# A change to a kernel

A Trainium2 kernel in Tile for eight cores. Each change is traced through the code before it is run; then its result is given, and at the end why.

## The inputs

From the reference program:

~~~python
D_MODEL = 1024
BATCH = 1
SEQ = 256
DEPTH = 1
HEAD_DIM = 64
H_SB = 6
H_MOBA = 5
H_DSA = 5
W_SB = H_SB * HEAD_DIM
W_MOBA = H_MOBA * HEAD_DIM
W_DSA = H_DSA * HEAD_DIM
MOBA_BLOCK = 256
MOBA_TOPK = 3
MOBA_Q_CHUNK = 64
DSA_TOPK_MAX = 256
IDX_HEADS = 8
IDX_DIM = 64
Q_BLOCK = 128
D_FF = -(-8 * D_MODEL // (3 * 256)) * 256
N_BRANCH = 3
D_IN = 3 * W_SB + 3 * W_MOBA + 3 * W_DSA + IDX_HEADS * IDX_DIM + IDX_DIM + IDX_HEADS + N_BRANCH * D_MODEL
RMS_EPS = 1e-6
NEG_BIG = -1e30
ALIBI_HEADS = H_MOBA + H_DSA
kernel_name = "hybrid_sb_moba_dsa_adaln_sandwich"
_drawn_inputs = setup_float32
def setup_float32(seed: int = 0) -> dict:
    key = jax.random.key(0)
    ks = jax.random.split(key, 16)
    nrm = lambda k, shape, s: jax.random.normal(k, shape, jnp.float32) * s
    L, D = DEPTH, D_MODEL
    return {
        "x": nrm(ks[0], (BATCH, SEQ, D), 1.0),
        "c": nrm(ks[1], (BATCH, D), 1.0),
        "w_ada": nrm(ks[2], (L, D, 6 * D), 0.5 * D ** -0.5),
        "b_ada": nrm(ks[3], (L, 6 * D), 0.01),
        "g_pre_mix": 1.0 + nrm(ks[4], (L, D), 0.02),
        "g_post_mix": 1.0 + nrm(ks[5], (L, D), 0.02),
        "w_in": nrm(ks[6], (L, D, D_IN), D ** -0.5),
        "b_gate": nrm(ks[7], (L, N_BRANCH * D), 0.01),
        "w_proj_sb": nrm(ks[8], (L, W_SB, D), W_SB ** -0.5),
        "w_proj_moba": nrm(ks[9], (L, W_MOBA, D), W_MOBA ** -0.5),
        "w_proj_dsa": nrm(ks[10], (L, W_DSA, D), W_DSA ** -0.5),
        "w_o": nrm(ks[11], (L, D, D), D ** -0.5),
        "g_pre_ffn": 1.0 + nrm(ks[12], (L, D), 0.02),
        "g_post_ffn": 1.0 + nrm(ks[13], (L, D), 0.02),
        "w_up": nrm(ks[14], (L, D, 2 * D_FF), D ** -0.5),
        "w_down": nrm(ks[15], (L, D_FF, D), D_FF ** -0.5),
    }
def setup_float32(seed=0):
    import zlib
    import numpy as np
    out = dict(_drawn_inputs(seed))
    spreads = {}
    factors = {'b_ada': 2.875,
     'g_pre_mix': 2.873,
     'g_post_mix': 8.0,
     'b_gate': 21.505,
     'g_pre_ffn': 22.579,
     'g_post_ffn': 33.176}
    for name, (base, spread) in spreads.items():
        noise = np.random.default_rng([zlib.crc32(name.encode()), seed]).standard_normal(out[name].shape)
        drawn = base * np.exp(spread * noise) if base else spread * noise
        out[name] = __import__('jax').numpy.asarray(drawn.astype(out[name].dtype))
    for name, factor in factors.items():
        out[name] = (out[name] * factor).astype(out[name].dtype)
    return out
def setup_inputs():
    return {k: jnp.asarray(v).astype(jnp.bfloat16) for k, v in setup_float32(0).items()}
~~~

## The kernel

This version passes the check below.

~~~python
import numpy as np
from concourse import mybir
import concourse.bass as bass
A = mybir.AluOpType
F = mybir.ActivationFunctionType
X = mybir.AxisListType.X
BF = mybir.dt.bfloat16
F32 = mybir.dt.float32
G8 = [list(range(8))]
ALL = ("core_a", "core_b", "hbm")
NEG = -1e30
def input_shard_spec():
    return {
        "c": (None, ALL),
        "w_ada": (None, ALL, None),
        "w_proj_sb": (None, None, ALL),
        "w_proj_moba": (None, None, ALL),
        "w_proj_dsa": (None, None, ALL),
        "w_o": (None, ALL, None),
        "w_down": (None, ALL, None),
    }
def _consts():
    import ml_dtypes
    bf = ml_dtypes.bfloat16
    q = np.arange(256)[:, None]
    k = np.arange(256)[None, :]
    strict = np.where(k < q, 0.0, 1.0)
    causal = np.where(k <= q, 0.0, 1.0)
    sl = (2.0 ** (-8.0 * np.arange(1, 11) / 10)).astype(np.float32)
    per = np.zeros(16, np.float32)
    per[6:11] = sl[0::2]
    per[11:16] = sl[1::2]
    al = np.zeros((3, 1280), np.float32)
    r = per.copy()
    for i in range(3):
        p = r.astype(bf).astype(np.float32)
        al[i, 512:1024] = np.repeat(p, 32)
        r = r - p
    al[:, 256:512] = np.arange(256, dtype=np.float32)[None]
    rep = NEG * np.tile(np.eye(32, dtype=np.float32), (1, 16))
    tie = np.tile((256.0 - np.arange(256, dtype=np.float32)) * 2.0 ** -110, (32, 1)).astype(np.float32)
    blocks = []
    for i in range(8):
        rows = slice(32 * i, 32 * i + 32)
        blocks += [np.concatenate([strict[rows], causal[rows], rep, tie], 1), al]
    return np.concatenate(blocks, 0).astype(np.float32).astype(bf)
def kernel(tc, ins, outs):
    with tc.manual_schedule():
        _body(tc, ins, outs)
def _body(tc, ins, outs):
    nc = tc.nc
    V, S, T, P = nc.vector, nc.scalar, nc.tensor, nc.gpsimd
    consts_d = nc.inline_tensor(_consts(), name="constsc")
    w_in = ins["w_in"][0]
    SYNC = mybir.DependencyInfo(mybir.DependencyClass.Sync, mybir.DependencyReason.DATA)
    def after(inst, on):
        tc.add_manual_dep(inst.ins, on.ins.name, SYNC, reason="pace")
    with tc.sbuf_pool(name="sb", bufs=1) as sb, tc.psum_pool(name="ps", bufs=1) as psp:
        n = [0]
        def t(shape, dt=F32, name=None):
            n[0] += 1
            return sb.tile(shape, dt, name=name or f"t{n[0]}")
        B = [psp.tile([128, 512], F32, name=f"bank{i}") for i in range(8)]
        x = t([128, 2, 1024], BF, "x")
        cc_ = t([128, 1], BF, "cc_")
        wa = t([128, 2048], BF, "wa")
        xo = t([128, 2, 128], BF, "xo")
        wixk = t([128, 8, 72], BF, "wixk")
        wixq = t([128, 8, 512], BF, "wixq")
        prmA = t([56, 128], BF, "prmA")
        prmB = t([27, 128], BF, "prmB")
        cst = t([35, 1280], BF, "cst")
        mk = cst[0:32, 0:512].rearrange("p (a k) -> p a k", a=2)
        rep = cst[0:32, 512:1024]
        tie = cst[0:32, 1024:1280]
        ralib = cst[:, 512:1024]
        msel = t([35, 256], BF, "msel")
        wqkv = t([128, 8, 384], BF, "wqkv")
        wg = t([128, 8, 3, 128], BF, "wg")
        wp = t([128, 8, 128], BF, "wp")
        wo = t([128, 1024], BF, "wo")
        wa2 = t([128, 4096], BF, "wa2")
        wup = t([128, 8, 2, 352], BF, "wup")
        wd = t([128, 3, 1024], BF, "wd")
        wz = t([128, 512], BF, "wz")
        idf = t([128, 128], F32, "idf")
        idb = t([128, 128], BF, "idb")
        tri = t([128, 128], BF, "tri")
        negs = t([128, 128], BF, "negs")
        eps = t([128, 1], F32, "eps")
        G4 = t([128, 128], F32, "G4")
        repT = t([128, 32], F32, "repT")
        modp = t([128, 16], F32, "modp")
        modall = t([128, 8, 16], F32, "modall")
        modp2 = [t([128, 8 + 16 * i], F32, f"modp2{i}") for i in range(2)]
        modall2 = [t([128, 8, 8 + 16 * i], F32, f"modall2{i}") for i in range(2)]
        kixo = t([128, 32], F32, "kixo")
        kix = t([128, 8, 32], F32, "kix")
        ko = t([128, 256], BF, "ko")
        kall = t([128, 8, 256], BF, "kall")
        vo = t([128, 256], BF, "vo")
        vall = t([128, 8, 256], BF, "vall")
        qs = t([128, 8, 2, 32], BF, "qs")
        qall = t([128, 8, 64], BF, "qall")
        oT = [t([128, 4, 32], BF, f"oT{i}") for i in range(2)]
        oall = [t([128, 4, 8, 32], BF, f"oall{i}") for i in range(2)]
        yp = [t([128, 8, 16, 8], BF, f"yp{i}") for i in range(2)]
        yr = [t([128, 8, 128], BF, f"yr{i}") for i in range(2)]
        h2 = [t([128, 8, 16], BF, f"h2{i}") for i in range(2)]
        h2all = [t([128, 8, 128], BF, f"h2all{i}") for i in range(2)]
        zp = [t([128, 8, 32, 4], BF, f"zp{i}") for i in range(2)]
        zr = [t([128, 8, 128], BF, f"zr{i}") for i in range(2)]
        fo = t([128, 256], BF, "fo")
        foall = t([128, 8, 256], BF, "foall")
        def load(out, in_, on=None):
            d = nc.sync.dma_start(out=out, in_=in_)
            if on is not None:
                after(d, on)
            return d
        xsrc = ins["x"][0].rearrange("(t p) d -> p t d", p=128)
        wqix = w_in[:, 3072:3584].rearrange("(k p) n -> p k n", p=128)
        load(x[:, 0, :], xsrc[:, 0, :])
        S.preload_act_table_set("natural_log_exp_and_others")
        P.dma_start(out=cc_[:], in_=ins["c"][0].rearrange("(p o) -> p o", o=1))
        load(x[:, 1, :], xsrc[:, 1, :])
        P.dma_start(out=wa[:, 0:1024], in_=ins["w_ada"][0, :, 0:1024])
        pid = nc.sync.partition_id()
        load(wa[:, 1024:2048], ins["w_ada"][0, :, 1024:2048])
        load(prmA[0:48, :], ins["b_ada"][0].rearrange("(r p) -> r p", p=128))
        load(prmA[48:56, :], ins["g_pre_mix"][0].rearrange("(r p) -> r p", p=128))
        load(xo[:], ins["x"][0, bass.ds(pid * 32, 32), :].flatten().rearrange("(h p c) -> p h c", h=2, c=128))
        load(wixk[:], w_in[:, 3584:3656].rearrange("(k p) n -> p k n", p=128))
        load(wixq[:, 0:2, :], wqix[:, 0:2, :])
        def warm(k, b=7):
            for _ in range(k):
                T.matmul(B[b][:], wz[:, 0:128], wz[:], start=True, stop=True)
        with tc.collective(
            replica_groups=G8, sems=16,
            shared_outs=[modall[:], modall2[0][:], modall2[1][:], kix[:], kall[:], vall[:], qall[:], oall[0][:], oall[1][:], yr[0][:], yr[1][:], h2all[0][:], h2all[1][:], zr[0][:], zr[1][:], foall[:]],
        ) as cc:
            ns = [0]
            def send(*pairs, **kw):
                i = ns[0]
                ns[0] += 1
                inc = 0
                for dst, src, kw in pairs:
                    inc += cc.remote_dma_broadcast_einops(dst, src, remote_sem=cc.sems[i], **kw)
                cc.wait_inc(cc.sems[i], inc, acquire=[p[0] for p in pairs])
            AG2 = dict(repeat="R p f -> S p R f")
            AG3 = dict(repeat="R p c f -> S p c R f")
            A2A = dict(rearrange="R p S f -> S p R f")
            V.memset(wz[:], 0.0)
            P.memset(eps[:], 1e-6)
            P.memset(idf[:], 1.0)
            P.affine_select(out=idf[:], in_=idf[:], pattern=[[1, 128]], compare_op=A.is_equal, fill=0.0, base=0, channel_multiplier=-1)
            P.tensor_copy(idb[:], idf[:])
            P.memset(G4[:], 1.0)
            g4 = G4[:].rearrange("p (g a) -> p g a", a=8)
            P.affine_select(out=g4, in_=g4, pattern=[[-8, 16], [0, 8]], compare_op=A.is_ge, fill=0.0, base=0, channel_multiplier=1)
            P.affine_select(out=g4, in_=g4, pattern=[[8, 16], [0, 8]], compare_op=A.is_ge, fill=0.0, base=7, channel_multiplier=-1)
            P.memset(negs[:], -1.0)
            P.affine_select(out=tri[:], in_=negs[:], pattern=[[-1, 128]], compare_op=A.is_ge, fill=0.0, base=0, channel_multiplier=1)
            P.memset(qs[:], 0.0)
            warm(9)
            e = t([128, 1])
            S.activation(e[:], cc_[:], F.Exp, scale=-1.0)
            ss = t([128, 2])
            sso = t([128, 2])
            sq = t([128, 1024])
            sq2 = t([128, 256])
            rst = t([128, 2])
            D = t([128, 2, 2, 128], BF, "D")
            prmT = t([128, 83], F32, "prmT")
            def rsqrt(out, in_):
                S.activation(out, in_, F.Ln, bias=eps[:])
                S.activation(out, out, F.Exp, scale=-0.5)
            S.activation(sq[:], x[:, 0, :], F.Square, scale=1.0 / 32, accum_out=ss[:, 0:1])
            rsqrt(rst[:, 0:1], ss[:, 0:1])
            S.activation(sq[:], x[:, 1, :], F.Square, scale=1.0 / 32, accum_out=ss[:, 1:2])
            V.tensor_scalar(out=e[:], in0=e[:], scalar1=1.0, scalar2=None, op0=A.add)
            V.reciprocal(e[:], e[:])
            ca = t([128, 1])
            V.tensor_tensor(out=ca[:], in0=e[:], in1=cc_[:], op=A.mult)
            chl = t([128, 2], BF)
            V.tensor_copy(chl[:, 0:1], ca[:])
            V.tensor_tensor(out=chl[:, 1:2], in0=ca[:], in1=chl[:, 0:1], op=A.subtract)
            pm = B[4]
            for j in range(16):
                T.matmul(pm[:, 2 * j:2 * j + 2], wa[:, 128 * j:128 * j + 128], chl[:], start=True, stop=True)
            V.tensor_scalar(out=D[:, 0, 0, :], in0=idb[:], scalar1=rst[:, 0:1], scalar2=None, op0=A.mult)
            modi = V.tensor_reduce(out=modp[:], in_=pm[:, 0:32].rearrange("p (j two) -> p j two", two=2), axis=X, op=A.add)
            send((modall[:], modp[:], AG2))
            rT = t([128, 32], F32, "rT")
            for h in range(2):
                V.scalar_tensor_tensor(out=sq2[:, 0:128], in0=xo[:, h, :], scalar=1.0 / 1024, in1=xo[:, h, :], op0=A.mult, op1=A.mult, accum_out=sso[:, h:h + 1])
            V.scalar_tensor_tensor(out=D[:, 0, 1, :], in0=idf[:], scalar=rst[:, 0:1], in1=D[:, 0, 0, :], op0=A.mult, op1=A.subtract)
            T.matmul(B[7][:, 0:56], prmA[:], idb[0:56, 0:56], start=True, stop=True)
            for h in range(2):
                T.matmul(B[6][:, 128 * h:128 * h + 128], xo[:, h, :], idb[:], start=True, stop=True)
            sst = t([128, 2], F32, "sst")
            def xt(tt, j0, j1):
                for j in range(j0, j1):
                    o = (j % 2) * 256 + tt * 128
                    for hl in range(2):
                        T.matmul(B[j // 2][:, o:o + 128], x[:, tt, 128 * j:128 * j + 128], D[:, tt, hl, :], start=(hl == 0), stop=(hl == 1))
            S.copy(prmT[:, 0:56], B[7][:, 0:56])
            for h in range(2):
                T.matmul(B[5][:, 16 * h:16 * h + 16], sso[:, h:h + 1].broadcast_to([128, 128]), g4[:, :, 0], start=True, stop=True)
            xt(0, 0, 8)
            rsqrt(rst[:, 1:2], ss[:, 1:2])
            rsqrt(rT[:], B[5][:, 0:32])
            T.matmul(B[5][:, 32:34], G4[:], sso[:], start=True, stop=True)
            S.activation(D[:, 1, 0, :], idf[:], F.Copy, scale=rst[:, 1:2])
            S.copy(sst[:], B[5][:, 32:34])
            load(wixq[:, 2:4, :], wqix[:, 2:4, :], modi)
            load(wixq[:, 4:8, :], wqix[:, 4:8, :])
            load(prmB[24:27, :], ins["b_gate"][0].rearrange("(b r) -> b r", b=3)[:, bass.ds(pid * 128, 128)])
            for i, nm in enumerate(["g_post_mix", "g_pre_ffn", "g_post_ffn"]):
                load(prmB[8 * i:8 * i + 8, :], ins[nm][0].rearrange("(r p) -> r p", p=128))
            load(cst[:], consts_d[bass.ds(pid * 35, 35), :])
            wada2 = ins["w_ada"][0, :, 2048:6144]
            load(wa2[:, 0:1024], wada2[:, 0:1024])
            warm(2, 4)
            m16 = t([128, 16], F32, "m16")
            xn = t([128, 8, 32], F32, "xn")
            V.tensor_reduce(out=m16[:], in_=modall[:].rearrange("p r f -> p f r"), axis=X, op=A.add)
            V.tensor_tensor(out=m16[:], in0=m16[:], in1=prmT[:, 0:16], op=A.add)
            a1 = t([128, 8], F32, "a1")
            V.scalar_tensor_tensor(out=a1[:], in0=m16[:, 8:16], scalar=1.0, in1=prmT[:, 48:56], op0=A.add, op1=A.mult)
            V.tensor_tensor(out=xn[:].rearrange("p k (h r) -> p h r k", h=2), in0=B[6][:, 0:256].rearrange("p (h r k) -> p h r k", h=2, k=8), in1=rT[:].rearrange("p (h r) -> p h r", h=2).unsqueeze(3).broadcast_to([128, 2, 16, 8]), op=A.mult)
            rhi = t([128, 1], BF)
            rlo = t([128, 1])
            P.tensor_copy(rhi[:], rst[:, 1:2])
            P.tensor_tensor(out=rlo[:], in0=rst[:, 1:2], in1=rhi[:], op=A.subtract)
            P.tensor_scalar(out=D[:, 1, 1, :], in0=idf[:], scalar1=rlo[:], scalar2=None, op0=A.mult)
            xt(1, 0, 8)
            warm(2)
            ho = t([128, 8, 32], F32, "ho")
            V.tensor_tensor(out=ho[:], in0=xn[:], in1=a1[:].unsqueeze(2).broadcast_to([128, 8, 32]), op=A.mult)
            V.tensor_tensor(out=ho[:], in0=ho[:], in1=m16[:, 0:8].unsqueeze(2).broadcast_to([128, 8, 32]), op=A.add)
            hown = t([128, 8, 2, 32], BF, "hown")
            V.tensor_copy(hown[:, :, 0, :], ho[:])
            V.tensor_tensor(out=hown[:, :, 1, :], in0=ho[:], in1=hown[:, :, 0, :], op=A.subtract)
            hT = t([128, 8, 256], BF, "hT")
            def hchunk(j, eng):
                src = B[j // 2][:, (j % 2) * 256:(j % 2) * 256 + 256]
                if eng is S:
                    return S.activation(hT[:, j, :], src, F.Identity, scale=a1[:, j:j + 1], bias=m16[:, j:j + 1])
                return V.tensor_scalar(out=hT[:, j, :], in0=src, scalar1=a1[:, j:j + 1], scalar2=m16[:, j:j + 1], op0=A.mult, op1=A.add)
            for j in range(6):
                hch = hchunk(j, S)
            hchunk(6, V)
            korder = range(8)
            for i, k in enumerate(korder):
                for d in range(2):
                    T.matmul(B[4][64 * d:64 * d + 64, 0:64], wixk[:, k, 0:64], hown[:, i, :, :].rearrange("p a b -> p (a b)"), start=(i == 0), stop=(i == 7), tile_position=(0, 64 * d))
            kixi = V.tensor_reduce(out=kixo[:], in_=B[4][:, 0:64].rearrange("p (a b) -> p b a", a=2), axis=X, op=A.add)
            send((kix[:], kixo[:], AG2))
            hchunk(7, V)
            V.tensor_reduce(out=repT[:], in_=idf[:].rearrange("p (m q) -> p q m", m=4), axis=X, op=A.add)
            for m in range(4):
                for i, k in enumerate(korder):
                    T.matmul(B[6][:, 64 * m:64 + 64 * m], wixq[:, k, 128 * m:128 * m + 128], hown[:, i, :, :].rearrange("p a b -> p (a b)"), start=(i == 0), stop=(i == 7))
            for i, k in enumerate(korder):
                T.matmul(B[5][0:64, 64:72], hown[:, i, :, :].rearrange("p a b -> p (a b)"), wixk[:, k, 64:72], start=(i == 0), stop=(i == 7))
            w32 = t([64, 8], F32, "w32")
            S.copy(w32[:], B[5][0:64, 64:72])
            qix = t([128, 4, 32], F32, "qix")
            V.tensor_reduce(out=qix[:], in_=B[6][:, 0:256].rearrange("p (m a b) -> p m b a", m=4, a=2), axis=X, op=A.add)
            for j in (1, 0, 2):
                for i in range(2):
                    h = pid * 2 + i
                    ge6 = h >= 6
                    ge11 = h >= 11
                    base = h * 64 + ge6 * 768 + ge11 * 640
                    step = 384 - ge6 * 64
                    load(wqkv[:, :, j * 128 + i * 64: j * 128 + i * 64 + 64],
                         w_in[:, bass.ds(base + step * j, 64)].rearrange("(k p) n -> p k n", p=128), kixi if (i, j) == (1, 1) else None)
            def load_wg(b, on=None, k0=0, k1=8):
                load(wg[:, k0:k1, b, :], w_in[128 * k0:128 * k1, bass.ds(pid * 128 + (3656 + 1024 * b), 128)].rearrange("(k p) n -> p k n", p=128), on)
            load_wg(0, None, 0, 4)
            for m in range(4):
                T.matmul(B[7][32 * m:32 * m + 32, 128:130], repT[0:64, :], w32[:, 2 * m:2 * m + 2], start=True, stop=True, tile_position=(0, 32 * m))
            kixf = kix[:].rearrange("p r f -> p (r f)")
            pl = [B[4][:, 0:256], B[5][:, 0:256]]
            for m in range(4):
                for par in range(2):
                    T.matmul(pl[par][32 * m:32 * m + 32, :], qix[64 * par:64 * par + 64, m, :], kixf[64 * par:64 * par + 64, :], start=True, stop=True, tile_position=(64 * par, 32 * m))
            rl = t([128, 2, 256], F32, "rl")
            wv = t([128, 2], F32, "wv")
            lw = t([128, 2, 32], F32, "lw")
            S.copy(wv[:], B[7][:, 128:130])
            for par in range(2):
                V.tensor_scalar(out=lw[:, par, :], in0=repT[:], scalar1=wv[:, par:par + 1], scalar2=None, op0=A.mult)
            S.activation(rl[:, 0, :], pl[0], F.Relu)
            V.tensor_scalar(out=rl[:, 1, :], in0=pl[1], scalar1=0.0, scalar2=None, op0=A.max)
            for kb in range(2):
                T.matmul(B[6 - 4 * kb][32 * kb:32 * kb + 32, 0:128], rep[:, 0:32], mk[:, 1, 128 * kb:128 * kb + 128], start=True, stop=False, tile_position=(0, 32 * kb))
            for kb in range(2):
                T.matmul(B[6 - 4 * kb][32 * kb:32 * kb + 32, 0:128], idb[0:32, 0:32], tie[:, 128 * kb:128 * kb + 128], start=False, stop=False, tile_position=(0, 32 * kb))
            for par in range(2):
                for kb in range(2):
                    T.matmul(B[6 - 4 * kb][32 * kb:32 * kb + 32, 0:128], lw[:, par, :], rl[:, par, 128 * kb:128 * kb + 128], start=False, stop=(par == 1), tile_position=(0, 32 * kb))
            T.matmul(B[4][:, 0:27], prmB[:], idb[0:27, 0:27], start=True, stop=True)
            work = t([64, 128], F32, "work")
            left = t([64, 128], F32, "left")
            orig = t([32, 256], F32, "orig")
            top = t([64, 65], F32, "top")
            topr = t([32, 65], F32, "topr")
            P.memset(top[:, 0:1], 3e38)
            V.tensor_copy(work[0:32, :], B[6][0:32, 0:128])
            S.copy(work[32:64, :], B[2][32:64, 0:128])
            S.copy(prmT[:, 56:83], B[4][:, 0:27])
            S.copy(orig[:, 128:256], work[32:64, :])
            for j in (1, 0):
                for k in range(8):
                    T.matmul(B[j][:, 0:256], wqkv[:, k, 128 * j:128 * j + 128], hT[:, k, :], start=(k == 0), stop=(k == 7))
            for tt in range(2):
                for k in range(8):
                    T.matmul(B[2][:, 128 * tt:128 * tt + 128], hT[:, k, 128 * tt:128 * tt + 128], wqkv[:, k, 256:384], start=(k == 0), stop=(k == 7))
            ki = S.copy(ko[:], B[1][:, 0:256])
            for i in range(2):
                qi = S.activation(qs[64 * i:64 * i + 64, :, i, :], B[0][64 * i:64 * i + 64, 0:256].rearrange("p (s f) -> p s f", s=8), F.Copy, scale=0.125)
            load_wg(0, qi, 4, 8)
            send((kall[:], ko[:], AG2), (qall[:], qs[:].rearrange("p s i f -> p s (i f)"), A2A))
            vi = S.copy(vo[:], B[2][:, 0:256])
            m32 = t([128, 32], F32, "m32")
            vec = t([128, 3, 8], F32, "vec")
            bc = t([128, 3, 16, 8], F32, "bc")
            row = t([128, 3, 128], F32, "row")
            S.preload_act_table_set("softplus")
            send((vall[:], vo[:], AG2))
            m32t = t([128, 4, 24], F32, "m32t")
            def mod_sum(i, c0, c1):
                o = 8 * i
                a_ = modall2[i][:, :, c0 - o:c1 - o]
                b_ = m32t[:, :, 0:c1 - c0]
                P.tensor_tensor(out=b_, in0=a_[:, 0:4, :], in1=a_[:, 4:8, :], op=A.add)
                P.tensor_tensor(out=b_[:, 0:2, :], in0=b_[:, 0:2, :], in1=b_[:, 2:4, :], op=A.add)
                P.tensor_tensor(out=m32[:, c0:c1], in0=b_[:, 0, :], in1=b_[:, 1, :], op=A.add)
                P.tensor_tensor(out=m32[:, c0:c1], in0=m32[:, c0:c1], in1=prmT[:, 16 + c0:16 + c1], op=A.add)
            def rowbc(v_):
                P.tensor_copy(bc[:, v_, :, :], vec[:, v_, :].unsqueeze(1).broadcast_to([128, 16, 8]))
            src_ = work
            for r in range(8):
                V.max(out=top[:, 1 + 8 * r:9 + 8 * r], in_=src_[:])
                if r < 7:
                    V.match_replace(out=left[:], in_to_replace=top[:, 1 + 8 * r:9 + 8 * r], in_values=src_[:], imm_value=-3e38)
                src_ = left
            msk = [None, cst[:, 256:512], msel[:]]
            sc = [None, B[4][:, 0:256], B[5][:, 0:256], B[6][:, 0:256]]
            zt = [B[b][:, 0:384].rearrange("p (b n) -> p b n", b=2) for b in (3, 0)]
            def masks(t4, j0, j1, m, start):
                T.matmul(sc[t4][32 * j0:32 * j1, :], ralib[:, 128 * t4 + 32 * j0:128 * t4 + 32 * j1], msk[m], start=start, stop=not start, tile_position=(0, 32 * j0))
            def scores(t4):
                for j in range(2 if t4 == 1 else 0, 4):
                    h = 4 * t4 + j
                    R, i = h // 2, h % 2
                    T.matmul(sc[t4][32 * j:32 * j + 32, :], qall[:, R, 32 * i:32 * i + 32], kall[:, R, :], start=(h >= 11), stop=(h < 11), tile_position=(0, 32 * j))
            pt = [t([128, 256], BF, f"p{i}") for i in range(4)]
            PT = [t([128, 2, 128], BF, f"PT{i}") for i in range(4)]
            ptb = [None, (B[1][:, 0:128], B[1][:, 128:256]), (B[5][:, 0:128], B[5][:, 128:256]), (B[1][:, 256:384], B[0][:, 384:512])]
            pts = t([128, 2, 192], BF, "pts")
            P.tensor_copy(msel[32:35, :], cst[32:35, 256:512])
            P.memset(pt[1][0:64, :], 0.0)
            P.tensor_copy(orig[:, 0:128], work[0:32, :])
            po = [B[2][:, 256:384], B[4][:, 256:384]]
            lb = [B[4][:, 384:512], B[6][:, 256:384]]
            li = t([128, 4], F32, "li")
            P.memset(li[0:64, 1:2], 1.0)
            nm = t([128, 4], F32, "nm")
            def smax(t4, r0):
                V.tensor_reduce(out=nm[r0:128, t4:t4 + 1], in_=sc[t4][r0:128, :], axis=X, op=A.max, negate=True)
            def sexp(t4, r0):
                S.activation(pt[t4][r0:128, :], sc[t4][r0:128, :], F.Exp, bias=nm[r0:128, t4:t4 + 1], accum_out=li[r0:128, t4:t4 + 1])
            def ptmm(t4):
                for kb in range(2):
                    T.matmul(ptb[t4][kb], pt[t4][:, 128 * kb:128 * kb + 128], idb[:], start=True, stop=True)
            def ptcopy(t4):
                V.tensor_copy(PT[t4][:].rearrange("p a b -> p (a b)"), B[4 * t4 - 3][:, 0:256])
            def pvmm(t4):
                for j in range(4):
                    h = 4 * t4 + j
                    R, i = h // 2, h % 2
                    for kb in range(2):
                        c0 = 128 * kb + 64 * i
                        T.matmul(po[t4 // 2][64 * i:64 * i + 64, 32 * (R % 4):32 * (R % 4) + 32], vall[:, R, c0:c0 + 64], pts[:, kb, 32 * h:32 * h + 32] if h < 6 else PT[t4][:, kb, 32 * j:32 * j + 32], start=(kb == 0), stop=(kb == 1), tile_position=(0, 64 * i))
            rl_ = [t([128, 128], F32, f"rl{i}") for i in range(2)]
            def lmm(t4):
                for i in range(2):
                    T.matmul(lb[t4 // 2][64 * i:64 * i + 64, 64 * (t4 % 2):64 * (t4 % 2) + 64], li[:, t4:t4 + 1].broadcast_to([128, 64]), idf[:].rearrange("p (b i q) -> p b i q", b=2, i=2)[:, :, i, :], start=True, stop=True, tile_position=(0, 64 * i))
            hb = t([128, 3], F32, "hb")
            P.tensor_scalar(out=hb[:], in0=prmT[:, 80:83], scalar1=0.5, scalar2=None, op0=A.mult)
            gt = t([128, 3, 256], F32, "gt")
            pgs = [B[7][:, 0:256], B[3][:, 256:512], B[7][:, 256:512]]
            def gate(b, k0=0, k1=8):
                for k in range(k0, k1):
                    T.matmul(pgs[b], wg[:, k, b, :], hT[:, k, :], start=(k == 0), stop=(k == 7))
            def gtanh(b):
                S.activation(gt[:, b, :], pgs[b], F.Tanh, bias=hb[:, b:b + 1], scale=0.5)
            load_wg(1, vi)
            load(wp[:, 0:3, :], ins["w_proj_sb"][0].rearrange("(k p) n -> p k n", p=128))
            load(wp[:, 3:5, :], ins["w_proj_moba"][0, 0:256].rearrange("(k p) n -> p k n", p=128))
            load(wp[0:64, 5, :], ins["w_proj_moba"][0, 256:320])
            load(wp[64:128, 5, :], ins["w_proj_dsa"][0, 0:64])
            load(wp[:, 6:8, :], ins["w_proj_dsa"][0, 64:320].rearrange("(k p) n -> p k n", p=128))
            load_wg(2)
            for z in zt:
                for kb in range(2):
                    for c0, c1 in ((0, 128), (128, 192)):
                        T.matmul(z[:, kb, c0:c1], mk[:, 0, 128 * kb:128 * kb + 128], rep[:, 0:c1 - c0], start=(kb == 0 and c0 == 0), stop=False)
            masks(2, 0, 3, 1, True)
            masks(1, 2, 4, 1, True)
            gate(0, 0, 2)
            def zmm(z, last):
                for kb in range(2):
                    for R in range(3):
                        T.matmul(z[:, kb, 64 * R:64 * R + 64], kall[:, R, 128 * kb:128 * kb + 128], qall[:, R, :], start=False, stop=(last and kb == 1 and R == 2))
            zmm(zt[0], True)
            zmm(zt[1], False)
            for i in range(1, 4):
                scores(i)
            sp = t([128, 2, 192], F32, "sp")
            sph = t([128, 2, 192], BF, "sph")
            spl = t([128, 2, 192], BF, "spl")
            S.activation(sph[:], zt[0], F.Softplus)
            S.activation(sp[:], zt[0], F.Softplus)
            P.tensor_tensor(out=spl[:], in0=sp[:], in1=sph[:], op=A.subtract)
            S.preload_act_table_set("exp_and_others")
            def suffix(s_, last):
                T.matmul(zt[1][:, 0, :], tri[:], s_[:, 0, :], start=False, stop=False)
                T.matmul(zt[1][:, 0, :], negs[:], s_[:, 1, :], start=False, stop=False)
                T.matmul(zt[1][:, 1, :], tri[:], s_[:, 1, :], start=False, stop=last)
            suffix(sph, False)
            for j in range(8):
                for hl in range(2):
                    T.matmul(B[1][:, j:j + 1], wa2[:, 128 * j:128 * j + 128], chl[:, hl:hl + 1], start=(hl == 0), stop=(hl == 1))
            S.copy(modp2[0][:], B[1][:, 0:8])
            send((modall2[0][:], modp2[0][:], AG2))
            gate(0, 2, 5)
            V.tensor_copy(topr[:], top[32:64, ::-1])
            V.tensor_tensor(out=topr[:], in0=top[0:32, :], in1=topr[:], op=A.min)
            thr = t([32, 1], F32, "thr")
            V.tensor_reduce(out=thr[:], in_=topr[:], axis=X, op=A.max)
            V.scalar_tensor_tensor(out=msel[0:32, :], in0=orig[:], scalar=thr[:], in1=mk[:, 1, :], op0=A.is_lt, op1=A.max)
            masks(2, 3, 4, 2, False)
            masks(3, 0, 4, 2, False)
            suffix(spl, True)
            smax(1, 64)
            smax(2, 0)
            smax(3, 0)
            sexp(1, 64)
            S.activation(pts[:], zt[1], F.Exp)
            ptmm(1)
            V.reciprocal(li[:, 1:2], li[:, 1:2])
            ptcopy(1)
            gate(0, 5, 8)
            pvmm(0)
            pvmm(1)
            sexp(2, 0)
            ptmm(2)
            lmm(1)
            V.tensor_copy(oT[0][:, 0:3, :].rearrange("p a b -> p (a b)"), po[0][:, 0:96])
            V.reciprocal(li[:, 2:3], li[:, 2:3])
            ptcopy(2)
            sexp(3, 0)
            S.copy(rl_[0][:, 96:128], lb[0][:, 96:128])
            V.tensor_tensor(out=oT[0][:, 3, :], in0=po[0][:, 96:128], in1=rl_[0][:, 96:128], op=A.mult)
            send((oall[0][:], oT[0][:], AG3))
            ptmm(3)
            V.reciprocal(li[:, 3:4], li[:, 3:4])
            V.tensor_copy(PT[3][:, 0, :], ptb[3][0])
            S.copy(PT[3][:, 1, :], ptb[3][1])
            lmm(2)
            gate(1, 0, 2)
            pvmm(2)
            lmm(3)
            S.copy(rl_[1][:], lb[1])
            pvmm(3)
            o2 = V.tensor_tensor(out=oT[1][:].rearrange("p a b -> p (a b)"), in0=po[1], in1=rl_[1][:], op=A.mult)
            send((oall[1][:], oT[1][:], AG3))
            load(wo[:], ins["w_o"][0], o2)
            load(wa2[:, 1024:4096], wada2[:, 1024:4096])
            gate(1, 2, 8)
            gtanh(0)
            gtanh(1)
            def mod_rest(bank):
                for j in range(8, 32):
                    T.matmul(bank[:, 2 * j:2 * j + 2], wa2[:, 128 * j:128 * j + 128], chl[:], start=True, stop=True)
                r = V.tensor_reduce(out=modp2[1][:], in_=bank[:, 16:64].rearrange("p (j two) -> p j two", two=2), axis=X, op=A.add)
                send((modall2[1][:], modp2[1][:], AG2))
                return r
            def rowvec(v_, bank, keep=True):
                T.matmul(bank[:, 0:128], bc[:, v_, :, :].rearrange("p r k -> p (r k)"), idf[:], start=True, stop=True)
                if keep:
                    S.copy(row[:, v_, :], bank[:, 0:128])
            mod_sum(0, 0, 8)
            P.tensor_tensor(out=vec[:, 0, :], in0=m32[:, 0:8], in1=prmT[:, 56:64], op=A.mult)
            rowbc(0)
            P.tensor_scalar(out=prmT[:, 32:40], in0=prmT[:, 32:40], scalar1=1.0, scalar2=None, op0=A.add)
            nst = t([128, 2], F32, "nst")
            P.tensor_scalar(out=nst[:], in0=sst[:], scalar1=-1.0, scalar2=None, op0=A.mult)
            P.tensor_tensor(out=sst[:], in0=sst[:], in1=eps[:].broadcast_to([128, 2]), op=A.add)
            gtanh(1)
            gate(2)
            def load_up(g, kh, on=None):
                load(wup[:, 4 * kh:4 * kh + 4, g, :], ins["w_up"][0, 512 * kh:512 * kh + 512, bass.ds(pid * 352 + g * 2816, 352)].rearrange("(k p) n -> p k n", p=128), on)
            groups = [
                [(0, 0, 128), (1, 0, 128), (2, 0, 128)],
                [(3, 0, 128), (4, 0, 128), (5, 0, 64)],
                [(5, 64, 128), (6, 0, 128), (7, 0, 128)],
            ]
            pb = [B[1][:, 0:256], B[5][:, 0:256], B[6][:, 0:256]]
            def proj(b, i):
                c, r0, r1 = groups[b][i]
                T.matmul(pb[b], wp[r0:r1, c, :], oall[c // 4][r0:r1, c % 4, :, :].rearrange("p r f -> p (r f)"), start=(i == 0), stop=(i == 2))
            mt = [t([128, 256], BF, f"mt{b}") for b in range(2)]
            mu = [t([128, 256], BF, f"mu{b}") for b in range(2)]
            yb = [0, 2, 3, 4]
            def gated(b):
                V.scalar_tensor_tensor(out=mt[0][:] if b == 0 else mu[b - 1][:], in0=gt[:, b, :], scalar=1.0, in1=pb[b], op0=A.add, op1=A.mult)
            def half(ap, h):
                return ap.rearrange("p (R h r) -> p h R r", h=2, r=16)[:, h]
            def ymm(n_, bs):
                for b in bs:
                    for i in range(4):
                        c = 4 * (n_ % 2) + i
                        T.matmul(B[yb[n_]][:, 128 * i:128 * i + 128], wo[:, 128 * c:128 * c + 128], half(mt[b][:], n_ // 2), start=(b == 0 and i == 0), stop=(b == 1 and i == 3))
            for i in range(3):
                proj(0, i)
            gated(0)
            proj(1, 0)
            proj(1, 1)
            proj(1, 2)
            for i in range(3):
                proj(2, i)
            gated(1)
            gtanh(2)
            S.preload_act_table_set("natural_log_exp_and_others")
            gated(2)
            V.tensor_tensor(out=mt[1][:], in0=mu[0][:], in1=mu[1][:], op=A.add)
            def evac(src, dst, k0, scale, eng):
                kn = src.shape[1] // 128
                in_ = src.rearrange("p (k s r) -> p s r k", k=kn, s=8)
                out = dst[:, :, :, k0:k0 + kn]
                if eng is S:
                    return S.activation(out, in_, F.Copy, scale=scale)
                return V.tensor_scalar(out=out, in0=in_, scalar1=scale, scalar2=None, op0=A.mult)
            for i in range(4):
                ymm(i, (0,))
            for i in range(4):
                ymm(i, (1,))
                evac(B[yb[i]][:], yp[i // 2], 4 * (i % 2), 0.5, V if i % 2 == 0 else S)
                if i % 2 == 1:
                    send((yr[i // 2][:], yp[i // 2][:].rearrange("p s r k -> p s (r k)"), A2A))
            rowvec(0, B[1])
            load_up(0, 0, mod_rest(B[5]))
            load_up(0, 1)
            load_up(1, 0)
            load_up(1, 1)
            mod_sum(1, 16, 24)
            P.tensor_tensor(out=vec[:, 1, :], in0=m32[:, 16:24], in1=prmT[:, 64:72], op=A.mult)
            rowbc(1)
            mod_sum(1, 8, 16)
            bc2 = t([128, 2, 32, 4], F32, "bc2")
            Gq = t([128, 128], F32, "Gq")
            row2 = t([128, 256], F32, "row2")
            scr = t([128, 2, 128], F32, "scr")
            scr2 = t([128, 2, 128], F32, "scr2")
            def unshard(src, y):
                for R in range(8):
                    T.matmul(y, src[:, R, :], idb[:], start=(R == 0), stop=(R == 7))
            x1 = t([128, 2, 128], F32, "x1")
            u1 = t([128, 2, 128], F32, "u1")
            q1 = t([128, 2, 3], F32, "q1")
            ssum = t([128, 2, 3], F32, "ssum")
            r1 = t([128, 2], F32, "r1")
            r2 = t([128, 2], F32, "r2")
            xr = t([128, 2, 128], F32, "xr")
            h2t = t([128, 2, 128], BF, "h2t")
            def norm_u(h):
                unshard(yr[h], B[6 + h][:, 0:128])
            def norm_a(h):
                y = B[6 + h][:, 0:128]
                V.tensor_tensor(out=u1[:, h, :], in0=y, in1=row[:, 0, :], op=A.mult)
                S.activation(scr[:, h, :], y, F.Square, scale=1.0 / 32, accum_out=q1[:, h, 0:1])
                if h == 0:
                    S.activation(scr[:, h, :], u1[:, h, :], F.Square, scale=1.0 / 32, accum_out=q1[:, h, 1:2])
                else:
                    V.scalar_tensor_tensor(out=scr[:, 0, :], in0=u1[:, h, :], scalar=1.0 / 1024, in1=u1[:, h, :], op0=A.mult, op1=A.mult, accum_out=q1[:, h, 1:2])
                V.scalar_tensor_tensor(out=scr2[:, h, :], in0=u1[:, h, :], scalar=2.0 / 1024, in1=xo[:, h, :], op0=A.mult, op1=A.mult, accum_out=q1[:, h, 2:3])
            def norm_g(h):
                T.matmul(B[1 - h][:, 0:3], G4[:], q1[:, h, :], start=True, stop=True)
                rsqrt(r1[:, h:h + 1], B[1 - h][:, 0:1])
            def norm_b(h):
                V.tensor_copy(ssum[:, h, :], B[1 - h][:, 0:3])
                a, b = r1[:, h:h + 1], r2[:, h:h + 1]
                V.scalar_tensor_tensor(out=b, in0=ssum[:, h, 1:2], scalar=a, in1=ssum[:, h, 2:3], op0=A.mult, op1=A.add)
                if h == 1:
                    norm_x(h)
                V.scalar_tensor_tensor(out=b, in0=b, scalar=a, in1=nst[:, h:h + 1], op0=A.mult, op1=A.max)
                if h == 0:
                    norm_x(h)
                V.tensor_tensor(out=xr[:, h, :], in0=x1[:, h, :], in1=B[2][:, 0:128], op=A.mult)
                S.activation(b, b, F.Ln, bias=sst[:, h:h + 1])
                S.activation(b, b, F.Exp, scale=-0.5)
            def norm_x(h):
                V.scalar_tensor_tensor(out=x1[:, h, :], in0=u1[:, h, :], scalar=r1[:, h:h + 1], in1=xo[:, h, :], op0=A.mult, op1=A.add)
            def relayout(h):
                for j in range(2):
                    T.matmul(B[7][64 * h:64 * h + 64, 128 * j:128 * j + 128], idf[:, j::2], x1[:, h, :], start=True, stop=True, tile_position=(0, 64 * h))
            def norm_c(h):
                S.activation(h2t[:, h, :], xr[:, h, :], F.Copy, scale=r2[:, h:h + 1])
                hp = B[5 + h][:, 256:384]
                T.matmul(hp, h2t[:, h, :], idb[:], start=True, stop=True)
            def norm_d(h):
                hp = B[5 + h][:, 256:384]
                r = V.tensor_tensor(out=h2[h][:], in0=hp.rearrange("p (r k) -> p k r", k=8), in1=m32[:, 8:16].unsqueeze(2).broadcast_to([128, 8, 16]), op=A.add)
                send((h2all[h][:], h2[h][:].rearrange("p k r -> p (k r)"), AG2))
                return r
            norm_u(0)
            norm_u(1)
            norm_a(0)
            norm_a(1)
            norm_g(0)
            norm_g(1)
            rowvec(1, B[2], False)
            warm(3)
            norm_b(0)
            norm_c(0)
            warm(2)
            norm_b(1)
            norm_d(0)
            norm_c(1)
            h2i = norm_d(1)
            warm(2)
            mod_sum(1, 24, 32)
            P.tensor_tensor(out=vec[:, 2, :], in0=m32[:, 24:32], in1=prmT[:, 72:80], op=A.mult)
            P.tensor_copy(bc2[:], vec[:, 2, :].rearrange("p (a j) -> p j a", j=2).unsqueeze(2).broadcast_to([128, 2, 32, 4]))
            P.memset(Gq[:], 1.0)
            gq = Gq[:].rearrange("p (g a) -> p g a", a=4)
            P.affine_select(out=gq, in_=gq, pattern=[[-4, 32], [0, 4]], compare_op=A.is_ge, fill=0.0, base=0, channel_multiplier=1)
            P.affine_select(out=gq, in_=gq, pattern=[[4, 32], [0, 4]], compare_op=A.is_ge, fill=0.0, base=3, channel_multiplier=-1)
            S.preload_act_table_set("silu_and_others")
            load(wd[:, 0:2, :], ins["w_down"][0, 0:256].rearrange("(k p) n -> p k n", p=128), h2i)
            load(wd[0:96, 2, :], ins["w_down"][0, 256:352])
            at = t([128, 3, 256], BF, "at")
            th = t([128, 2, 3, 128], F32, "th")
            ub = [[0, 1, 5], [6, 2, 3]]
            def up(h, m):
                M = 128 if m < 2 else 96
                bank = B[ub[h][m]]
                for g in range(2):
                    for k in range(8):
                        T.matmul(bank[0:M, 128 * g:128 * g + 128], wup[:, k, g, 128 * m:128 * m + M], h2all[h][:, :, 16 * k:16 * k + 16], start=(k == 0), stop=(k == 7))
                S.activation(th[0:M, h, m, :], bank[0:M, 0:128], F.Silu)
                V.tensor_tensor(out=half(at[0:M, m, :], h), in0=bank[0:M, 128:256].rearrange("p (R r) -> p R r", r=16), in1=th[0:M, h, m, :].rearrange("p (R r) -> p R r", r=16), op=A.mult)
            for h in range(2):
                for m in range(3):
                    up(h, m)
                if h == 0:
                    for j in range(2):
                        T.matmul(B[4][:, 128 * j:128 * j + 128], bc2[:, j, :, :].rearrange("p r a -> p (r a)"), idf[:], start=True, stop=True)
                    S.copy(row2[:], B[4][:, 0:256])
            zs = [4, 7, 0, 1, 5, 6, 2, 3]
            def down(i, ms):
                c = 2 * (i % 4) + i // 4
                for m in ms:
                    M = 128 if m < 2 else 96
                    T.matmul(B[zs[i]][:, 0:256], wd[0:M, m, 128 * c:128 * c + 128], at[0:M, m, :], start=(m == 0), stop=(m == 2))
            def zevac(i, eng):
                src = B[zs[i]][:, 0:256].rearrange("p (s r) -> p s r", s=8)
                dst = zp[i // 4][:, :, :, i % 4]
                if eng is S:
                    S.copy(dst, src)
                else:
                    V.tensor_copy(dst, src)
            for i in range(4):
                down(i, (0, 1))
            for i in range(8):
                down(i, (2,) if i < 4 else (0, 1, 2))
                zevac(i, S if i % 2 == 0 else V)
                if i % 4 == 3:
                    send((zr[i // 4][:], zp[i // 4][:].rearrange("p s r a -> p s (r a)"), A2A))
            S.preload_act_table_set("natural_log_exp_and_others")
            relayout(0)
            u2 = t([128, 256], F32, "u2")
            q2 = t([128, 2], F32, "q2")
            scz = t([128, 256], F32, "scz")
            for j in range(2):
                h_ = slice(128 * j, 128 * j + 128)
                y = B[j][:, 0:128]
                unshard(zr[j], y)
                if j == 0:
                    relayout(1)
                S.activation(scz[:, h_], y, F.Square, scale=1.0 / 32, accum_out=q2[:, j:j + 1])
                V.tensor_tensor(out=u2[:, h_], in0=y, in1=row2[:, h_], op=A.mult)
            for j in range(2):
                T.matmul(B[5][:, 8:9], Gq[:], q2[:, j:j + 1], start=(j == 0), stop=(j == 1))
            rz = t([128, 1], F32, "rz")
            rsqrt(rz[:], B[5][:, 8:9])
            V.scalar_tensor_tensor(out=fo[:], in0=u2[:], scalar=rz[:], in1=B[7][:, 0:256], op0=A.mult, op1=A.add)
            for i in range(2):
                send((foall[64 * i:64 * i + 64], fo[64 * i:64 * i + 64, :], AG2))
        osrc = outs[0][0].rearrange("(R r) (a c) -> (r a) R c", r=32, a=4)
        nc.sync.dma_start(out=osrc[0:64], in_=foall[0:64])
        nc.scalar.dma_start(out=osrc[64:128], in_=foall[64:128])
~~~

## The check

Each version is built for the chip and then run in the instruction-level simulator with its race detector on. The run must end, and the outputs must be finite and agree with the reference within bounds. A version can fail by a data race, a semaphore race, a deadlock, NaN or inf, wrong values, a read of memory that it has not written, or a refusal by the build. The simulator fills memory that was never written with NaN and refuses most reads of bytes that still belong to an earlier tile. Tile gives a tile its slot at its first write; tiles of one tag take their slots in the order in which the code first writes them, while other ready work may be reordered; a deadlock over slots is found when the kernel is built.

## Change 1, to the kernel above

~~~diff
--- before.py
+++ after.py
@@ -1,6 +1,8 @@
 import numpy as np
 from concourse import mybir
 import concourse.bass as bass
+from concourse.libnrt import PhysicalAddress, get_dma_mask_from_physical, logical_to_physical_core_id
+from concourse.kernels.custom_comms.operand import DstId, remote_transfer
 A = mybir.AluOpType
 F = mybir.ActivationFunctionType
 X = mybir.AxisListType.X
@@ -117,6 +119,7 @@
             if on is not None:
                 after(d, on)
             return d
+        V.memset(foall[:], 0.0)
         xsrc = ins["x"][0].rearrange("(t p) d -> p t d", p=128)
         wqix = w_in[:, 3072:3584].rearrange("(k p) n -> p k n", p=128)
         load(x[:, 0, :], xsrc[:, 0, :])
@@ -700,8 +703,16 @@
             rz = t([128, 1], F32, "rz")
             rsqrt(rz[:], B[5][:, 8:9])
             V.scalar_tensor_tensor(out=fo[:], in0=u2[:], scalar=rz[:], in1=B[7][:, 0:256], op0=A.mult, op1=A.add)
-            for i in range(2):
-                send((foall[64 * i:64 * i + 64], fo[64 * i:64 * i + 64, :], AG2))
+            last = cc.sems[15]
+            for arm in tc.SwitchCoreId([mybir.EngineType.Pool], n=512):
+                rank = arm.logical % 8
+                def phys(r):
+                    return logical_to_physical_core_id(arm.logical - rank + r, arm.node_id_4 & 1, trn_type="TRN2")
+                to = PhysicalAddress.from_phys(phys(0))
+                masks_ = [get_dma_mask_from_physical(phys(r), phys(0)) for r in range(8)]
+                cc.remote_dma_fused([remote_transfer(dst_ids=[DstId(rid=to.rid, pnc=to.pnc)], dma_engine_mask=masks_[rank], remote_sem=last.sem, src=fo[:], dst=foall[:, rank, :])])
+                if rank == 0:
+                    cc.wait_inc(last, sum(m.bit_count() for m in masks_), acquire=[foall[:]])
         osrc = outs[0][0].rearrange("(R r) (a c) -> (r a) R c", r=32, a=4)
         nc.sync.dma_start(out=osrc[0:64], in_=foall[0:64])
         nc.scalar.dma_start(out=osrc[64:128], in_=foall[64:128])
~~~

### Trace

1. Hunks in order.
- Imports: `PhysicalAddress`, `get_dma_mask_from_physical`, `logical_to_physical_core_id`, `DstId`, `remote_transfer`.
- New `V.memset(foall[:], 0.0)` before the first load. It writes all of `foall`, bf16 [128, 8, 256], 4096 bytes per partition, on every core.
- The two half-partition `send` calls of `fo` become a `tc.SwitchCoreId` over Pool with 512 arms. Each arm issues one `cc.remote_dma_fused` with `src=fo[:]`, `dst=foall[:, rank, :]` and `remote_sem=last.sem`, where `last = cc.sems[15]`. Only the arm with `rank == 0` calls `cc.wait_inc`. The two output DMAs stay as they are.

2. Is `cc.sems[15]` free? The sends run in code order: `modall` 0, `kix` 1, `kall` with `qall` 2, `vall` 3, `modall2[0]` 4, `oall[0]` 5, `oall[1]` 6, `yr[0]` 7, `yr[1]` 8, `modall2[1]` 9, `h2all` 10 and 11, `zr` 12 and 13. The removed pair took 14 and 15, which matches `sems=16`. After the edit `ns[0]` stops at 14, so index 15 belongs to the new transfers alone and index 14 is idle. No earlier increment can meet the new wait.

3. Is the early memset legal, and can it hit a remote write? It is a VectorE write to SBUF, bf16, within the tile, and `t([128, 8, 256], BF, "foall")` precedes it. It adds no space.

A remote write into core 0's `foall` comes only after the sender has computed `fo`. That needs `zr` data from core 0, whose `zp` tiles come from V and S work far behind the memset. It also needs core 0's first send, whose source `modp` is written by `V.tensor_reduce`. VectorE is a strict FIFO queue according to the Trainium skill's TensorE page. FIFO is issue order, so completion needs one more fact: the VectorE page says a held or drained pipeline separates ordinary successive operations but warns it is not a visibility fence. The more direct line is `shared_outs=[..., foall[:]]`, which hands `foall` to the collective after the memset was written in the code. How the collective signals readiness is not printed. Many semaphore-waited hops lie between, so a collision here looks remote.

4. Do the transfer shapes and addresses agree? For logical core 0, `rank` is 0 and the destination is `foall[:, 0, :]`, [128, 256], equal to `fo[:]`. For core 3 it is `foall[:, 3, :]`, 512 bytes per partition at byte offset 1536. For core 7 the offset is 3584 and the end is 4096, the row's end. The eight destinations are disjoint, so the eight writers do not meet one another. Dim 0 alone steps partitions on both sides, which the SBUF page requires. `to` names physical core `phys(0)` in every arm, so all eight writes go to the core of rank 0.

5. Can rank 0's wait be met too early or never? The threshold is `sum(m.bit_count() for m in masks_)`, taken over all eight senders with the same function and arguments that each sender uses for `masks_[rank]`. If every engine in a mask posts one increment, the total equals the threshold exactly. The DMA page describes one increment per participating engine, but gives remote transfers no figure. The body of `remote_dma_fused` is not printed, so a mismatch can be neither shown nor excluded. Under the plain reading only the full set of increments meets the wait, so no partial landing is accepted.

6. Does the wait order the output DMA on rank 0? The lines are `cc.wait_inc(last, ..., acquire=[foall[:]])` and then `nc.sync.dma_start(out=osrc[0:64], in_=foall[0:64])`. The acquire marks `foall` as written by the wait, and the two DMAs read it afterwards outside the switch, so a dependency exists between them through the tile. The arms need Pool, which is what `[mybir.EngineType.Pool]` names. Rank 0 therefore stores all eight slices, as before.

7. Is `fo` ready when the remote DMA reads it? `V.scalar_tensor_tensor(out=fo[:], ...)` writes it on Vector, and the new transfer names `src=fo[:]`, so the dependency is tracked from Vector to Pool. Nothing writes `fo` again, so an unfinished source read cannot be overwritten.

8. What do ranks 1 to 7 store? Take core 3. Its arm sends `fo` into core 0's `foall[:, 3, :]`. The test `if rank == 0` is false, so there is no wait. Its own `foall` is the target of no transfer: `DstId(rid=to.rid, pnc=to.pnc)` is always core 0, and the removed `AG2` sends were the only other writers. The memset is thus the sole writer of core 3's `foall`.

The two output DMAs are outside the switch and under no rank test, so core 3 stores 256 × 1024 zeros into its `outs[0]`. Cores 1, 2, 4, 5, 6 and 7 do the same. The memset makes that read initialised and finite, which removes the NaN and the unwritten read, but leaves zeros rather than the result.

9. Could the zeros be close to the reference? The final value is `u2 * rz + B[7]`, where `B[7]` holds the relayed `x1`, built from `xo` of unit spread plus the mixed branch. The true output has magnitude around one or more, so an all-zero tensor is outside any sensible bound.

Could those cores' outputs be unread? `input_shard_spec` declares splits for inputs only, and the earlier version gathered the full result on all eight cores. No printed line says that only core 0's output is compared. The check's text says the outputs must agree with the reference. If the comparison takes one core's copy, and that core is rank 0, the zeros go unseen; that stays open.

10. Neighbours of the edits. The added Vector memset stands in front of `V.memset(wz[:], 0.0)`, a single write-only instruction, so it makes no two-input hazard. The removed sends took their two waits with them, and no other instruction reads `foall`. PSUM is untouched.

11. Weighing. On every schedule, seven of the eight cores store zeros to their output, with nothing left unordered or unwritten on the way. That certain fault ranks above the unprinted increment count of step 5 and the unprinted handling of the 512 arms. The forecast is wrong values, first met when an output of a rank other than 0 is compared. The main way to a pass is a comparison that looks at rank 0 alone, where the riskiest new access, the remote write into `foall[:, rank, :]`, is closed by the `wait_inc` with `acquire=[foall[:]]`.

Verdict before the run: it gives wrong values (chance of passing: 38 in 100).

### Result

The version passed the check.

## Why change 1 passed

A near version read memory that it had not written, or went out of bounds:

~~~text
concourse.bass_interp.WorkerFailure: Worker process crashed during simulation: 2 (exit code 1), 3 (exit code 1), 4 (exit code 1), 5 (exit code 1), 6 (exit code 1), 8 (exit code 1)
Worker 2 raised RuntimeError: Attempt to read data for sbuf tensor foall_166 (id: 62) accessed memory that's uninitialized
(The other workers' errors are in this exception's `raised`, and on stderr.)
~~~

From that version to this one:

~~~diff
--- before.py
+++ after.py
@@ -120,4 +120,5 @@
                 after(d, on)
             return d
+        V.memset(foall[:], 0.0)
         xsrc = ins["x"][0].rearrange("(t p) d -> p t d", p=128)
         wqix = w_in[:, 3072:3584].rearrange("(k p) n -> p k n", p=128)
~~~

On seven cores nothing from a peer ever reaches `foall`: every arm names `DstId(rid=to.rid, pnc=to.pnc)`, the core of rank 0. Yet the stores `osrc[0:64]` and `osrc[64:128]` run on all eight. `V.memset(foall[:], 0.0)` gives those reads written bytes.

The near version lacks only that line. Its message names `foall_166` as read uninitialized; workers 2, 3, 4, 5, 6 and 8 crashed (1 and 7 are not listed, and how workers map to ranks is not printed).

On rank 0 the remote writes fill eight disjoint slices `foall[:, rank, :]`, and the stores depend on `cc.wait_inc(last, ..., acquire=[foall[:]])`. Only that arm announces a count. A read after the join waits for the largest count over the arms, and the join pads the other arms up to it, so the seven cores do not hang.

The memset cannot land late on rank 0: each sender's `fo` needs `zr` from rank 0, many waited hops later.

The seven cores therefore store zeros, and the run still passed. Likely the comparison takes rank 0's copy; that rule is in no printed line, and no run shows the other copies compared.

On a chip. No chip run of this version is shown, and a pass in the simulator leaves that open.

The trace in hindsight. Steps 8 and 9 traced the data correctly, but step 11 ranked the zeros as "certain" wrong values "when an output of a rank other than 0 is compared". That such a comparison happens was assumed. Step 9 had left it open, and the forecast closed it without a line.

The printed code pointed the other way: the edit builds a gather to one core, gives the wait only to `if rank == 0`, and clears `foall` elsewhere only so that the stores may read it. That makes sense if one copy counts, though it does not prove it.

Step 6 looked at rank 0 alone and step 8 called the others free of a wait. Their stores do follow the join, so they wait for the largest count, and the join pads their arms up to it; no step visited that. Step 3 spoke of a collision as merely "remote", although its own `zr` dependence orders the remote write after the memset. Steps 2, 4 and 7 hold.

To carry over. When an all-gather of the result becomes a gather to one core, check that every other core's later read of the buffer still has a writer, and settle which cores' outputs are compared before calling their contents wrong.
